# A change to a kernel

A Trainium2 kernel in raw Bass. Each change is traced through the code before it is run; then its result is given, and at the end why.

## The inputs

From the reference program:

~~~python
D_MODEL = 1024
BATCH = 1
SEQ = 1024
DEPTH = 1
DEC_BATCH = 1
DEC_SEQ = 64
PAST_LEN = 256
CHUNK = 64
HEAD_DIM = 64
QBLOCK = 128
EPS = 1e-6
A_HEADS = 4
B_HEADS = 4
B_KV_HEADS = 2
B_WINDOW = 128
B_PREV_CHUNKS = B_WINDOW // CHUNK
C_HEADS = 4
C_QK_DIM = HEAD_DIM // 2
D_HEADS = 4
D_PREV_CHUNKS = 8
D_BAND = D_PREV_CHUNKS * CHUNK
D_REL_CLIP = 128
T5_BUCKETS = 32
T5_MAX_DIST = 128
T5_HEADS = B_HEADS + C_HEADS
FFN_HIDDEN = -(-8 * D_MODEL // (3 * 256)) * 256
IN_SPLITS = (A_HEADS * HEAD_DIM, A_HEADS * HEAD_DIM, A_HEADS * HEAD_DIM,
             B_HEADS * HEAD_DIM, B_KV_HEADS * HEAD_DIM, B_KV_HEADS * HEAD_DIM,
             C_HEADS * HEAD_DIM, C_HEADS * HEAD_DIM, C_HEADS * HEAD_DIM,
             D_HEADS * HEAD_DIM, D_HEADS * HEAD_DIM, D_HEADS * HEAD_DIM)
IN_WIDTH = sum(IN_SPLITS)
MIX_WIDTH = (A_HEADS + B_HEADS + C_HEADS + D_HEADS) * HEAD_DIM
kernel_name = 'hybrid_stream_encoder_step'
F32 = jnp.float32
_drawn_inputs = setup_inputs
def setup_inputs(seed: int = 0) -> dict:
    key = jax.random.key(seed)
    ks = jax.random.split(key, 20)
    nrm = jax.random.normal
    lb = min(B_WINDOW, PAST_LEN)
    ld = min(D_BAND, PAST_LEN)
    return {
        'x_prompt': nrm(ks[0], (BATCH, SEQ, D_MODEL), F32),
        'x_sample': nrm(ks[1], (DEC_BATCH, DEC_SEQ, D_MODEL), F32),
        'cache_a_kv': nrm(ks[2], (DEPTH, DEC_BATCH, PAST_LEN, 2, A_HEADS, HEAD_DIM), F32),
        'cache_b_kv': nrm(ks[3], (DEPTH, DEC_BATCH, lb, 2, B_KV_HEADS, HEAD_DIM), F32),
        'cache_c_kv': nrm(ks[4], (DEPTH, DEC_BATCH, PAST_LEN, 2, C_HEADS, HEAD_DIM), F32),
        'cache_d_kv': nrm(ks[5], (DEPTH, DEC_BATCH, ld, 2, D_HEADS, HEAD_DIM), F32),
        'norm_attn_g': 1.0 + 0.02 * nrm(ks[6], (DEPTH, D_MODEL), F32),
        'w_in': nrm(ks[7], (DEPTH, D_MODEL, IN_WIDTH), F32) * D_MODEL ** -0.5,
        'w_out': nrm(ks[8], (DEPTH, MIX_WIDTH, D_MODEL), F32) * MIX_WIDTH ** -0.5,
        'b_sinks': 0.5 * nrm(ks[9], (DEPTH, B_HEADS), F32),
        'c_lambda': 0.1 * nrm(ks[10], (DEPTH, 4, C_QK_DIM), F32),
        'c_subln_g': 1.0 + 0.02 * nrm(ks[11], (DEPTH, HEAD_DIM), F32),
        'd_rel_bias': 0.1 * nrm(ks[12], (DEPTH, 2 * D_REL_CLIP + 1, D_HEADS), F32),
        't5_bias': 0.1 * nrm(ks[13], (T5_BUCKETS, T5_HEADS), F32),
        'norm_ffn_g': 1.0 + 0.02 * nrm(ks[14], (DEPTH, D_MODEL), F32),
        'w_gate': nrm(ks[15], (DEPTH, D_MODEL, FFN_HIDDEN), F32) * D_MODEL ** -0.5,
        'w_up': nrm(ks[16], (DEPTH, D_MODEL, FFN_HIDDEN), F32) * D_MODEL ** -0.5,
        'w_down': nrm(ks[17], (DEPTH, FFN_HIDDEN, D_MODEL), F32) * FFN_HIDDEN ** -0.5,
        'final_norm_g': 1.0 + 0.02 * nrm(ks[18], (D_MODEL,), F32),
    }
def setup_inputs(seed=0):
    import zlib
    import numpy as np
    out = dict(_drawn_inputs(seed))
    spreads = {}
    factors = {'norm_attn_g': 2.732,
     'b_sinks': 64.0,
     'c_lambda': 5.618,
     'c_subln_g': 6.926,
     'd_rel_bias': 8.0,
     'norm_ffn_g': 4.244,
     'final_norm_g': 8.433,
     'cache_a_kv': 2.687}
    for name, (base, spread) in spreads.items():
        noise = np.random.default_rng([zlib.crc32(name.encode()), seed]).standard_normal(out[name].shape)
        drawn = base * np.exp(spread * noise) if base else spread * noise
        out[name] = __import__('jax').numpy.asarray(drawn.astype(out[name].dtype))
    for name, factor in factors.items():
        out[name] = (out[name] * factor).astype(out[name].dtype)
    return out
~~~

## The kernel

This version passes the check below. Parts that the changes do not touch are left out, as marked.

~~~python
from contextlib import ExitStack
import numpy as np
import concourse.bass as bass
from concourse import mybir
F32 = mybir.dt.float32
F32R = mybir.dt.float32r
ALU = mybir.AluOpType
ACT = mybir.ActivationFunctionType
AX = mybir.AxisListType.X
P = 128
D_MODEL = 1024
SEQ = 1024
DEC = 64
PAST = 256
ROWS = SEQ + DEC
NT = 9
ND = D_MODEL // P
IN_WIDTH = 2816
NIN = IN_WIDTH // P
FFN = 2816
NF = FFN // P
CHUNKS = [(0, 384), (384, 384), (768, 320)]
EPS = 1e-6
NEG = -1e30
LAM_INIT = 0.2
STRIP = 384
QT = {"A": 0, "B": 6, "C": 10, "D": 16}
KTILE = {"A": 2, "B": 8, "C": 12, "D": 18}
K_TILES = [2, 3, 8, 12, 13, 18, 19]
V_TILES = [4, 5, 9, 14, 15, 20, 21]
KC = {"A": 0, "B": 2, "C": 3, "D": 5}
ROW_OFF = {"A": 0, "B": 256, "C": 384, "D": 640}
KV_W = 896
# ... lines 34 to 36 left out
def rows_of(j):
    return P if j < NT - 1 else DEC
# ... lines 39 to 41 left out
        self.rows = rows_of(i)
        own = PAST // P if i == SAMPLE else i
        self.first = max(0, own - REACH[mixer])
        self.past = own - self.first
        self.last_w = self.rows
        self.width = self.past * P + self.last_w
# ... lines 48 to 54 left out
        kv = head // 2 if mixer == "B" else head
# ... lines 56 to 69 left out
def build(nc, x_prompt, x_sample, cache_a, cache_b, cache_c, cache_d, norm_attn_g, w_in, w_out,
# ... lines 71 to 74 left out
    NJ, NU = len(jobs), len(units)
# ... lines 76 to 93 left out
    first_job = {m: next(j.n for j in jobs if j.mixer == m) for m in "ABCD"}
    first_unit = {m: unit_of[first_job[m]] for m in "ABCD"}
    p_batches = [n for key, n in sorted(batches.items(), key=lambda kv: kv[1]) if key[0] == "p"]
    p_index = {n: i for i, n in enumerate(p_batches)}
    with ExitStack() as ctx:
        def sem(name):
            return ctx.enter_context(nc.semaphore(name))
        def sb(name, shape, dt=F32, to=None):
            return (to or ctx).enter_context(nc.sbuf_tensor(name, shape, dt))
        acc = ctx.enter_context(nc.psum_tensor("acc", [P, 8 * 512], F32))
        def bank(b, width=512, rows=P, at=0):
            return acc[0:rows, b * 512 + at:b * 512 + at + width]
        ident = sb("ident", [P, P])
        gain_attn = sb("gain_attn", [P, ND])
        gain_ffn = sb("gain_ffn", [P, ND])
# ... lines 109 to 113 left out
        sinks = sb("sinks", [P, 4])
        lam = sb("lam", [P, 8])
# ... lines 116 to 123 stand in the diff
        xlo = sb("xlo", [P, ND, ROWS], F32R, x_split)
        x_split.close()
        r1 = ExitStack()
        v_rows = sb("v_rows", [P, NT, KV_W], F32, r1)
        v_cache = sb("v_cache", [P, 2, KV_W], F32, r1)
        kT_cache = sb("kT_cache", [P, 7, PAST], F32, r1)
# ... lines 130 to 135 stand in the diff
        v_cache_r = sb("v_cache_r", [P, 2, KV_W], F32R, r1r)
        kT_cache_r = sb("kT_cache_r", [P, 7, PAST], F32R, r1r)
        sb("over_bias", [P, 12, 2 * P], F32, r1r)
        kT_swap_r = sb("kT_swap_r", [P, ROWS + P], F32R, r1r)
# ... lines 140 to 143 left out
        hT = sb("hT", [P, NIN, ROWS], F32, r2)
# ... lines 145 to 161 left out
        x1 = sb("x1", [P, NT, D_MODEL], F32)
        p1 = ExitStack()
# ... lines 164 to 176 stand in the diff
        k_hi = sb("k_hi", [P, 2, ROWS + PAST], F32R, p3)
        v_hi = sb("v_hi", [P, NT + 2, 256], F32R, p3)
        o_rows = sb("o_rows", [P, 2, 256], F32, p3)
        probs_e = sb("probs_e", [P, 2, D_MODEL], F32, p3)
# ... lines 181 to 183 left out
        wo_hi = sb("wo_hi", [P, ND, D_MODEL], F32R, p4)
        p4.close()
        dn_hi = sb("dn_hi", [P, 2, D_MODEL], F32R)
# ... lines 187 to 199 stand in the diff
        pt_lo = [hT_r[:, 20 + s, 0:D_MODEL].rearrange("p (b q) -> p b q", q=P) for s in range(2)]
        WO_TILE = [2, 3, 4, 5, 8, 12, 0, 1]
        EARLY_WO = 6
        wo_raw = [hT[:, t, 0:D_MODEL] for t in WO_TILE]
        wo_lo = [hT_r[:, t, 0:D_MODEL] for t in WO_TILE]
# ... lines 205 to 211 stand in the diff
        ms_done = sem("ms_done")
        rstd_ready = sem("rstd_ready")
        xs_ready = sem("xs_ready")
        xt_ready = sem("xt_ready")
        xg_ready = sem("xg_ready")
        xhi_ready = sem("xhi_ready")
        xlo_ready = sem("xlo_ready")
        win_loaded = [sem(f"win_loaded{s}") for s in range(2)]
        win_hi_ready = sem("win_hi_ready")
        win_split = sem("win_split")
        proj_ready = sem("proj_ready")
        proj_copied = sem("proj_copied")
        cache_in = sem("cache_in")
        select_in = sem("select_in")
        strip_ready = sem("strip_ready")
        strip_col = sem("strip_col")
# ... lines 228 to 240 stand in the diff
        lam_exp = sem("lam_exp")
        scores_ready = sem("scores_ready")
# ... lines 243 to 245 left out
        keep_masked = sem("keep_masked")
# ... lines 247 to 256 left out
        pv_done = sem("pv_done")
# ... lines 258 to 275 left out
        xt2_ready = sem("xt2_ready")
        xg2_ready = sem("xg2_ready")
        xhi2_ready = sem("xhi2_ready")
        xlo2_ready = sem("xlo2_ready")
# ... lines 280 to 299 left out
        def x_dram(j):
            return xp[j] if j < NT - 1 else xsm
        win_v = w_in.rearrange("l (d p) e -> p (l d) e", p=P)
# ... lines 303 to 307 left out
        cache_v = {m: c.rearrange("l b t s h e -> (l b t) s (h e)") for m, c in caches.items()}
# ... lines 309 to 312 left out
        width = {"A": 256, "B": 128, "C": 256, "D": 256}
        def kv_target(m, j):
            if j == NT - 1:
                t = kv_sample[m]
                return t[t.shape[0] - DEC:t.shape[0]]
            t = kv_prompt[m]
            at = j * P - (SEQ - t.shape[0])
# ... lines 320 to 343 stand in the diff
                cols = slice(at, to)
                parts = [(hT[:, t + i, cols], q_hi[:, i, cols], hT_r[:, t + i, cols]) for i in range(2)]
                if m == "B":
                    return parts + [(hT[:, k, cols], k_hi[:, 0, cols], hT_r[:, k, cols]),
# ... lines 348 to 386 left out
        def wait_weights(eng, u):
            mixer = units[u][0].mixer
            if mixer == "A":
                eng.wait_ge(weights_ready, u + 1)
            elif mixer == "C":
                eng.wait_ge(combined, u + 1 - first_unit["C"])
            else:
                eng.wait_ge(exp_done, units[u][-1].n + 1)
# ... lines 395 to 399 left out
        a_jobs = sum(job.mixer == "A" for job in jobs)
        def slot_free(eng, n):
            if n >= 4:
# ... lines 403 to 423 stand in the diff
            with sp.Fori(0, NIN // 2 - 1) as i:
                for s in range(2):
# ... lines 426 to 471 stand in the diff
            for e in range(EARLY_WO):
                sp.dma_start(wo_raw[e], wout_v[:, e]).then_inc(wo_loaded[e], 16)
# ... lines 474 to 476 left out
            for j in range(NT):
                if j == 2:
                    sp.wait_ge(o_split, 3 * ND)
                sp.dma_start(x1[0:rows_of(j), j], x_dram(j)).then_inc(x1_loaded[j], 16)
            def load_ffn(i, s):
                if s < 4:
                    src = (wg_v, wu_v)[s % 2][:, :, bass.ds((i * 2 + s // 2) * P, P)]
                    dst = ffn_raw[:, RAW[s]].rearrange("p (d n) -> p d n", n=P)
                else:
                    src = wd_v[bass.ds((i * 2 + (s - 4)) * P, P), :]
                    dst = ffn_raw[:, RAW[s]]
                sp.dma_start(dst, src).then_inc(raw_loaded[s], 16)
# ... lines 489 to 501 left out
            sp.dma_start(gain_fin[:], bass.AP(final_norm_g.tensor, 0, [[0, P], [1, D_MODEL]]))\
                .then_inc(gain_fin_in, 16)
            ypr = y_prompt.rearrange("a (j p) d -> (a j) p d", p=P)
            for j in range(NT):
# ... lines 506 to 512 stand in the diff
        @block.tensor
        def _(pe):
            def split_product(out, a_hi, a_lo, b_hi, b_lo, first, last):
                pe.matmul(out, a_hi, b_hi, start=first, stop=False)
                pe.matmul(out, a_hi, b_lo, start=False, stop=False)
                return pe.matmul(out, a_lo, b_hi, start=False, stop=last)
            def turn_x(xs, ready, used, done, base):
                def tile(j):
                    n = rows_of(j)
                    pe.wait_ge(ready, j + 1)
                    for half in range(2):
                        t = 2 * j + half
                        if t >= 4:
                            pe.wait_ge(used, t - 3)
                        for q in range(4):
                            d = 4 * half + q
                            mm = pe.transpose(bank(base + t % 4, n, at=q * P),
                                              xs(j)[0:n, d * P:(d + 1) * P], ident[0:n, 0:n])
# ... lines 531 to 542 stand in the diff
                        pe.wait_ge(proj_copied, u_done * 3 + (3 * s + c - 2))
                    out = bank(4 + c, n)
                    for d in range(ND):
# ... lines 546 to 565 stand in the diff
                if kind in "kv":
                    j, _, tiles = info
# ... lines 568 to 586 stand in the diff
                if m == "B":
                    tile = int(job.head // 2 != job.head % 2)
                    low = kT_swap_r[p, 0:ROWS] if tile else hT_r[p, KTILE[m], :]
                    old = kT_swap_r[p, ROWS:ROWS + P] if tile else kT_cache_r[p, KC[m], P:PAST]
# ... lines 591 to 731 left out
        def batch_parts(u, b):
            job, n = units[u][0], batches[("p", u, b)]
            lo, hi = 4 * b, min(4 * b + 4, job.blocks)
            src = bank(4 + n % 2).rearrange("p (t q) -> p t q", q=P)
# ... lines 736 to 740 left out
        def _(act):
            def square(j, src, junk, col, done):
                n = rows_of(j)
                act.activation(junk[0:n], src[0:n], ACT.Square, accum_out=sumsq[0:n, col:col + 1])\
                    .then_inc(done, 1)
            def high_part(t, src, dst, ready, done):
                act.wait_ge(ready, t + 1)
                n = rows_of(t // 2)
                half = t % 2
# ... lines 750 to 789 stand in the diff
                src = acc[0:n, 2 * (job.n % 2) * 512:2 * (job.n % 2) * 512 + w]
                dst = prob_slot[job.n % 4][0:n, 0:w]
                if job.mixer == "A":
                    act.wait_ge(scores_ready, job.n + 1)
                    act.activation(dst, src, ACT.Sigmoid).then_inc(exp_done, 1)
                else:
                    if job.mixer == "B":
                        w += 1
                        src = acc[0:n, 2 * (job.n % 2) * 512:2 * (job.n % 2) * 512 + w]
                        dst = prob_slot[job.n % 4][0:n, 0:w]
                    act.wait_ge(max_ready, job.n + 1 - a_jobs)
                    act.activation(dst, src, ACT.Exp, scale=-1.0, bias=low_z[0:n, job.n:job.n + 1],
# ... lines 802 to 820 stand in the diff
                u = unit_at(r - NORM_LAG)
                if u is not None:
                    n = units[u][0].rows
                    act.wait_ge(pv_done, u + 1)
                    if u >= 2:
                        act.wait_ge(oT_turned, u - 1)
                    act.copy(oT_one[:, u % 2, 0:n], bank(6 + u % 2, n, 64)).then_inc(oT_copied, 1)
# ... lines 828 to 832 left out
                if u is not None:
                    for b in range(-(-units[u][0].blocks // 4)):
                        act.wait_ge(batch_ready, batches[("p", u, b)] + 1)
                        if b == 0 and u >= 2:
                            act.wait_ge(pv_done, u - 1)
# ... lines 838 to 869 left out
            act.wait_ge(xlo2_ready, 2 * NT)
# ... lines 871 to 879 left out
        def _(dve):
            steps = [0]
            def step(ins):
                steps[0] += 1
                ins.then_inc(vec_step, 1)
                dve.wait_ge(vec_step, steps[0])
            def scale_rows(j, src, dst, ready, col, done):
# ... lines 887 to 897 stand in the diff
                    .then_inc(done, 1)
            def split_raw(raw, hi, lo, hi_sem, hi_count, done):
                dve.tensor_copy(hi, raw).then_inc(hi_sem, 1)
                dve.wait_ge(hi_sem, hi_count)
                dve.tensor_tensor(lo, raw, hi.bitcast(F32), ALU.subtract).then_inc(done, 1)
            dve.memset(evac_scale[:], 1.0).then_inc(consts_ready, 1)
            dve.wait_ge(consts_ready, 1)
# ... lines 905 to 911 stand in the diff
                    dve.wait_ge(proj_ready, u * 3 - 3)
# ... lines 913 to 955 stand in the diff
            step(dve.tensor_tensor(lam[:, 4:5], lam[:, 3:4], lam[:, 2:3], ALU.subtract))
# ... lines 957 to 963 stand in the diff
                dve.wait_ge(scores_ready, job.n + 1)
# ... lines 965 to 970 stand in the diff
                if job.mixer == "D" and job.past == 4:
                    step(dve.memset(acc[64:P, base:base + 64], -NEG))
# ... lines 973 to 977 left out
                dve.tensor_tensor_reduce(s, s, bias[0:n, head, b0:b0 + near], 1.0, start, ALU.add, ALU.min,
                                         low_z[0:n, job.n:job.n + 1]).then_inc(max_ready, 1)
# ... lines 980 to 1035 left out
            for r in range(rounds):
# ... lines 1037 to 1046 left out
                if u is not None:
                    for b in range(-(-units[u][0].blocks // 4)):
                        dve.wait_ge(pt_hi_ready, p_index[batches[("p", u, b)]] + 1)
                        for src, to in batch_parts(u, b):
                            ins = dve.tensor_tensor(pt_lo[u % 2][to], src, pt_hi[u % 2][to].bitcast(F32), ALU.subtract)
# ... lines 1052 to 1080 left out
            for j in range(NT + 1):
                if j < NT:
                    n = rows_of(j)
                    dve.wait_ge(x1_loaded[j], 16)
                    for half in range(2):
# ... lines 1086 to 1089 left out
                        dve.wait_ge(mix_ready, t + 1)
                        part = x1[0:n, j, 512 * half:512 * half + 512]
                        dve.tensor_tensor(part, bank(t % 4, 512, n), part, ALU.add).then_inc(x1_added, 1)
# ... lines 1093 to 1099 stand in the diff
                if j == 0:
                    dve.wait_ge(gain_fin_in, 16)
                if j >= 2:
                    dve.wait_ge(y_stored[j % 2], 16 * (j // 2))
                dve.scalar_tensor_tensor(y_out[0:n, j % 2], x1[0:n, j], rstd[0:n, 2 * NT + j:2 * NT + j + 1],
                                         gain_fin[0:n], ALU.mult, ALU.mult).then_inc(y_ready, 1)
            def ffn(i, first, last):
                for q in range(6):
# ... lines 1108 to 1111 left out
                    dve.tensor_tensor(prod[:, q % 2, 0:n], bank(2 * (q % 2) + 1, n), silu[:, q % 2, 0:n],
                                      ALU.mult).then_inc(prod_done, 1)
# ... lines 1114 to 1145 left out
        def _(pool):
            pool.memset(ident[:], 0.0).then_inc(ident_ready, 1)
            pool.wait_ge(ident_ready, 1)
            pool.affine_select(out=ident[:], in_=ident[:], compare_op=ALU.not_equal, fill=1.0, base=0,
# ... lines 1150 to 1155 stand in the diff
                pool.wait_ge(sq, j + 1)
                pool.tensor_scalar(meansq[0:n, c], sumsq[0:n, c], 1.0 / D_MODEL, EPS, ALU.mult, ALU.add)\
                    .then_inc(ms, 1)
                pool.wait_ge(ms, j + 1)
                pool.tensor_tensor(rstd[0:n, c], meansq[0:n, c], minus_half[0:n, 0:1], ALU.pow).then_inc(done, 1)
            def low_part(t, src, hi, lo, hi_ready, done):
                n, half, j = rows_of(t // 2), t % 2, t // 2
                pool.wait_ge(hi_ready, t + 1)
                to = (slice(None), slice(4 * half, 4 * half + 4), slice(j * P, j * P + n))
                pool.tensor_tensor(lo[to], src.rearrange("p (q n) -> p q n", n=P)[:, :, 0:n],
                                   hi[to].bitcast(F32), ALU.subtract).then_inc(done, 1)
            for j in range(NT + 1):
                if j < NT:
# ... lines 1169 to 1180 stand in the diff
                    n = job.rows
                    pool.wait_ge(exp_done, r + 1)
                    own = prob_slot[r % 4][0:n, job.width - job.last_w:job.width]
                    pool.affine_select(out=own, in_=own, compare_op=ALU.is_gt, fill=1.0, base=0,
                                       pattern=[[-1, job.last_w]], channel_multiplier=1).then_inc(keep_masked, 1)
                if 1 <= r <= NJ and jobs[r - 1].mixer == "A":
# ... lines 1187 to 1190 left out
                    pool.tensor_tensor(prob_slot[(r - 1) % 4][0:n, 0:w], scan[:, D_MODEL - w + 1:D_MODEL + 1],
                                       scan[:, D_MODEL - w:D_MODEL], ALU.subtract).then_inc(weights_ready, 1)
# ... lines 1193 to 1215 left out
    rel = np.arange(STRIP - 1) - 255
# ... lines 1217 to 1242 left out
    args.append(nc.dram_tensor("strips_dram", (4, 3, STRIP), _mybir.dt.float32, kind="Internal").ap())
# ... lines 1244 to 1248 left out
~~~

## The check

Each version is built for the chip and then run in the instruction-level simulator with its race detector on. The run must end, and the outputs must be finite and agree with the reference within bounds. A version can fail by a data race, a semaphore race, a deadlock, NaN or inf, wrong values, a read of memory that it has not written, or a refusal by the build. The simulator fills memory that was never written with NaN and refuses most reads of bytes that still belong to an earlier tile. The race detector takes semaphore waits and drains, with what follows from them, as order. Queue order serves between TensorE's matmuls and transposes, except in the row-tile case below; on another engine it does not order a compute instruction's write after an earlier compute instruction's read, whatever the distance. It also counts as data races, when nothing orders them, two engines on one PSUM bank and 32-partition quadrant, reads included; two matmuls from different row tiles of one tiling mode into one bank and quadrant; and two Pool instructions in which different Q7 cores both read or both write the same 16 partitions, the cores being counted from each operand's start partition. A wait on an engine's compute instruction covers its earlier compute instructions. Most reads of SBUF or PSUM bytes last written under another tensor's name are refused, padding included.

## Change 1, to the kernel above

~~~diff
--- before.py
+++ after.py
@@ -116,8 +116,6 @@
         c_var = sb("c_var", [P, 12])
         lam_in = sb("lam_in", [P, 128])
         subln = sb("subln", [P, 64])
-        low_z = sb("low_z", [P, NJ])
-        row_sum = sb("row_sum", [P, NJ])
         row_inv = sb("row_inv", [P, NJ])
         x_split = ExitStack()
         xhi = sb("xhi", [P, ND, ROWS], F32R, x_split)
@@ -130,6 +128,8 @@
         bias = sb("bias", [P, 12, 2 * P], F32, r1)
         kT_swap = sb("kT_swap", [P, ROWS + P], F32, r1)
         probs_x = sb("probs_x", [P, D_MODEL], F32, r1)
+        low_z = sb("low_z", [P, NJ], F32, r1)
+        row_sum = sb("row_sum", [P, NJ], F32, r1)
         r1.close()
         r1r = ExitStack()
         v_rows_r = sb("v_rows_r", [P, NT, KV_W], F32R, r1r)
@@ -164,13 +164,12 @@
         win_raw = sb("win_raw", [P, 2, ND, P], F32, p1)
         win_hi = sb("win_hi", [P, 2, ND, P], F32R, p1)
         win_lo = sb("win_lo", [P, 2, ND, P], F32R, p1)
+        k_cache = sb("k_cache", [P, 2, KV_W], F32, p1)
+        bias_early = sb("bias_early", [P, 12, 2 * P], F32, p1)
         p1.close()
+        K_SLOTS = 6
         p2 = ExitStack()
-        k_cache = sb("k_cache", [P, 2, KV_W], F32, p2)
-        k_rows = sb("k_rows", [P, 2, KV_W], F32, p2)
-        select = sb("select", [P, 4, STRIP], F32, p2)
-        hankel = sb("hankel", [P, 12, 2 * P], F32, p2)
-        prep_room = sb("prep_room", [P, 1312], F32, p2)
+        k_rows = sb("k_rows", [P, K_SLOTS, KV_W], F32, p2)
         p2.close()
         p3 = ExitStack()
         q_hi = sb("q_hi", [P, 2, ROWS], F32R, p3)
@@ -187,13 +186,15 @@
         dn_lo = sb("dn_lo", [P, 2, D_MODEL], F32R)
         ffn_raw = sb("ffn_raw", [P, 6, D_MODEL], F32)
         RAW = [4, 5, 0, 1, 2, 3]
-        x_in = [hT[:, 19 + s, 0:D_MODEL] for s in range(3)]
-        xs1 = [hT[:, 17 + s, 0:D_MODEL] for s in range(2)]
-        xg1 = [hT[:, 16, 512 * s:512 * s + 512] for s in range(2)]
-        prep_space = prep_room[:]
-        strips = prep_space[0:4, 0:3 * STRIP].rearrange("h (g n) -> h g n", g=3)
-        flip = prep_space[:, 1152:1152 + P]
-        table = prep_space[:, 1280:1312].rearrange("p (c h) -> p c h", c=4)
+        x_in = [hT[:, 13 + j, 0:D_MODEL] for j in range(NT)]
+        xs1 = [hT[:, 9 + s, 0:D_MODEL] for s in range(3)]
+        xg1 = [hT[:, (8, 12)[s // 2], 512 * (s % 2):512 * (s % 2) + 512] for s in range(4)]
+        select = [hT[:, 1 + c, 0:STRIP] for c in range(4)]
+        strips = hT[0:4, 2:5, STRIP:2 * STRIP]
+        flip = hT[:, 1, STRIP:STRIP + P]
+        table = hT[:, 1, 512:544].rearrange("p (c h) -> p c h", c=4)
+        hankel = [hT[:, 5 + g, 0:D_MODEL] for g in range(3)]
+        SELECT_ROWS = (32, P, P, 1)
         prob_slot = [hT[:, 9, 0:D_MODEL], probs_x[:], probs_e[:, 0, :], probs_e[:, 1, :]]
         keep_scan = [hT[:, 4, 0:D_MODEL + 1], hT[:, 5, 0:D_MODEL + 1]]
         pt_hi = [hT_r[:, 14 + s, 0:D_MODEL].rearrange("p (b q) -> p b q", q=P) for s in range(2)]
@@ -205,7 +206,7 @@
         xs2 = hT[:, 10:12, 0:D_MODEL]
         xg2 = hT[:, 9, 0:D_MODEL].rearrange("p (s n) -> p s n", s=2)
         consts_in = sem("consts_in")
-        x_loaded = [sem(f"x_loaded{s}") for s in range(3)]
+        x_loaded = [sem(f"x_loaded{j}") for j in range(NT)]
         ident_ready = sem("ident_ready")
         consts_ready = sem("consts_ready")
         sq_done = sem("sq_done")
@@ -228,13 +229,17 @@
         strip_copied = sem("strip_copied")
         strips_out = sem("strips_out")
         hankel_in = sem("hankel_in")
+        flipped = sem("flipped")
         prep_ready = sem("prep_ready")
         prep_act = sem("prep_act")
         prep_dve = sem("prep_dve")
         flip_ready = sem("flip_ready")
         swap_in = sem("swap_in")
-        krow_out = [sem(f"krow_out{s}") for s in range(2)]
-        vrow_out = sem("vrow_out")
+        krow_out = [sem(f"krow_out{s}") for s in range(K_SLOTS)]
+        vrow_out = {m: sem(f"vrow_out_{m}") for m in "ABCD"}
+        vcache_in = sem("vcache_in")
+        bias_copied = sem("bias_copied")
+        bias_moved = sem("bias_moved")
         cache_moved = sem("cache_moved")
         bias_ready = sem("bias_ready")
         lam_step = sem("lam_step")
@@ -320,24 +325,37 @@
             return t[at:at + P] if at >= 0 else None
         N_KROW = [sum(kv_target(m, j) is not None for m in "ABCD") for j in range(NT)]
         block = ctx.enter_context(nc.Block())
-        N_CACHE_K = 7
-        N_BATCH_ROWS = 4 * NT
+        N_CACHE = 7
         prep = []
         n_eng = {"act": 0, "dve": 0}
         def add_prep(kind, info, engine):
             prep.append((kind, info, engine, n_eng[engine]))
             n_eng[engine] += 1
-        for j in range(NT):
-            for kind, tiles, engine in (("k", K_TILES, "act"), ("v", V_TILES, "dve")):
-                add_prep(kind, (j, 0, tiles[:4]), engine)
-                add_prep(kind, (j, 4, tiles[4:]), engine)
-        for b, lo, hi in ((0, 0, 2), (0, 3, 7), (1, 0, 4), (1, 4, 7)):
-            add_prep("c", (b, lo, hi), "act")
-        for pair in range(6):
-            add_prep("f", pair, "dve")
+        def add_rows(kind, tiles):
+            for j in range(NT):
+                add_prep(kind, (j, 0, tiles[:4]), "act")
+                add_prep(kind, (j, 4, tiles[4:]), "dve")
+        add_rows("k", K_TILES)
+        for (b, lo, hi), engine in zip(((0, 0, 2), (0, 3, 7), (1, 0, 4), (1, 4, 7)), ("act", "dve", "act", "dve")):
+            add_prep("c", (b, lo, hi), engine)
+        V_PREP = len(prep)
+        add_rows("v", V_TILES)
         def wait_prep(eng, n):
             _, _, engine, index = prep[n]
             eng.wait_ge(prep_act if engine == "act" else prep_dve, index + 1)
+        def copy_prep(eng, copy, n, kind, info, done):
+            eng.wait_ge(prep_ready, n + 1)
+            if kind == "c":
+                b, lo, hi = info
+                copy(kT_cache[:, lo:hi, b * P:(b + 1) * P],
+                     bank(n % 4, P * (hi - lo)).rearrange("p (k n) -> p k n", n=P)).then_inc(done, 1)
+                return
+            j, at, tiles = info
+            w, rows = P * len(tiles), rows_of(j)
+            if kind == "k" and j >= K_SLOTS:
+                eng.wait_ge(krow_out[j % K_SLOTS], 16 * N_KROW[j - K_SLOTS])
+            dst = k_rows[0:rows, j % K_SLOTS] if kind == "k" else v_rows[0:rows, j]
+            copy(dst[:, at * P:at * P + w], bank(n % 4, w, rows)).then_inc(done, 1)
         def qk_parts(m):
             t, k, c = QT[m], KTILE[m], KC[m]
             def cut(at, to):
@@ -403,21 +421,46 @@
                 eng.wait_ge(batch_ready, last_batch_of_unit[unit_of[n - 4]] + 1)
         @block.sync
         def _(sp):
-            sp.dma_start(x_in[0], x_dram(0)).then_inc(x_loaded[0], 16)
+            def load_x(j):
+                sp.dma_start(x_in[j][0:rows_of(j)], x_dram(j)).then_inc(x_loaded[j], 16)
+            def load_win(s):
+                sp.dma_start(win_raw[:, s], win_v[:, :, s * P:(s + 1) * P]).then_inc(win_loaded[s], 16)
+            load_x(0)
             sp.dma_start(gain_attn[:], norm_attn_g.rearrange("l (d p) -> p (l d)", p=P),
                          allow_slow_non_contiguous=True).then_inc(consts_in, 16)
-            for j in (1, 2):
-                sp.dma_start(x_in[j], x_dram(j)).then_inc(x_loaded[j], 16)
-            for s in range(2):
-                sp.dma_start(win_raw[:, s], win_v[:, :, s * P:(s + 1) * P]).then_inc(win_loaded[s], 16)
+            load_x(1)
+            load_x(2)
+            sp.dma_start(table[0:32, 0], t5_bias).then_inc(select_in, 16)
+            rel = d_rel_bias.rearrange("l r h -> (l r) h")
+            for c, n in ((0, P), (1, P), (2, 1)):
+                sp.dma_start(table[0:n, 1 + c, 0:4], rel[c * P:c * P + n]).then_inc(select_in, 16)
+            for c, n in enumerate(SELECT_ROWS):
+                sp.dma_start(select[c][0:n], bias_select[c, 0:n]).then_inc(select_in, 16)
+            load_win(0)
+            for j in range(3, NT):
+                load_x(j)
+            load_win(1)
             sp.dma_start(gain_ffn[:], norm_ffn_g.rearrange("l (d p) -> p (l d)", p=P),
                          allow_slow_non_contiguous=True).then_inc(consts_in, 16)
             sp.dma_start(sinks[:], bass.AP(b_sinks.tensor, 0, [[0, P], [1, 4]])).then_inc(consts_in, 16)
             sp.dma_start(subln[:], bass.AP(c_subln_g.tensor, 0, [[0, P], [1, 64]])).then_inc(consts_in, 16)
             sp.dma_start(lam_in[:], bass.AP(c_lambda.tensor, 0, [[0, P], [1, 128]])).then_inc(consts_in, 16)
-            for j in range(3, NT):
-                sp.wait_ge(xs_ready, j - 2)
-                sp.dma_start(x_in[j % 3][0:rows_of(j)], x_dram(j)).then_inc(x_loaded[j % 3], 16)
+            sp.wait_ge(strip_copied, 3)
+            sp.dma_start(strips_dram, strips).then_inc(strips_out, 16)
+            sp.wait_ge(strips_out, 16)
+            for g in range(3):
+                sp.dma_start(hankel[g].rearrange("p (h n) -> p h n", h=4),
+                             bass.AP(strips_dram.tensor, g * STRIP, [[1, P], [3 * STRIP, 4], [1, 2 * P]]))\
+                    .then_inc(hankel_in, 16)
+            def cached(which, kv, done):
+                for m in "ABCD":
+                    for b in range(2):
+                        if m == "B" and b == 0:
+                            continue
+                        rows = cache_v[m][0:P] if m == "B" else cache_v[m][b * P:(b + 1) * P]
+                        at = ROW_OFF[m]
+                        sp.dma_start(which[:, b, at:at + width[m]], rows[:, kv]).then_inc(done, 16)
+            cached(k_cache, 0, cache_in)
             for m in "BD":
                 kept = kv_sample[m].shape[0] - DEC
                 sp.dma_start(kv_sample[m][0:kept], cache_v[m][DEC:DEC + kept]).then_inc(cache_moved, 16)
@@ -426,46 +469,30 @@
                     sp.wait_ge(win_split, i * 2 + (s + 1))
                     sp.dma_start(win_raw[:, s], win_v[:, :, bass.ds((i * 2 + (2 + s)) * P, P)])\
                         .then_inc(win_loaded[s], 16)
-            sp.wait_ge(win_split, NIN)
-            sp.wait_ge(proj_ready, 3 * NIN)
-            for c in range(4):
-                sp.dma_start(select[:, c], bias_select[c]).then_inc(select_in, 16)
-            sp.dma_start(table[0:32, 0], t5_bias).then_inc(select_in, 16)
-            rel = d_rel_bias.rearrange("l r h -> (l r) h")
-            for c, n in ((0, P), (1, P), (2, 1)):
-                sp.dma_start(table[0:n, 1 + c, 0:4], rel[c * P:c * P + n]).then_inc(select_in, 16)
-            for m in "ABCD":
-                for b in range(2):
-                    if m == "B" and b == 0:
-                        continue
-                    rows = cache_v[m][0:P] if m == "B" else cache_v[m][b * P:(b + 1) * P]
-                    at = ROW_OFF[m]
-                    sp.dma_start(k_cache[:, b, at:at + width[m]], rows[:, 0]).then_inc(cache_in, 16)
-                    sp.dma_start(v_cache[:, b, at:at + width[m]], rows[:, 1]).then_inc(cache_in, 16)
-            sp.wait_ge(proj_copied, 3 * NIN)
-            for a, b in ((0, 64), (64, 0)):
-                sp.dma_start(kT_swap[a:a + 64, 0:ROWS], hT[b:b + 64, KTILE["B"], :]).then_inc(swap_in, 16)
-            sp.wait_ge(strip_copied, 3)
-            sp.dma_start(strips_dram, strips).then_inc(strips_out, 16)
-            sp.wait_ge(strips_out, 16)
-            for g in range(3):
-                sp.dma_start(hankel[:, 4 * g:4 * g + 4],
-                             bass.AP(strips_dram.tensor, g * STRIP, [[1, P], [3 * STRIP, 4], [1, 2 * P]]))\
-                    .then_inc(hankel_in, 16)
             for j in range(NT):
                 n = rows_of(j)
-                sp.wait_ge(prep_act, 2 * (j + 1))
-                sp.wait_ge(prep_dve, 2 * (j + 1))
+                wait_prep(sp, 2 * j)
+                wait_prep(sp, 2 * j + 1)
                 for m in "ABCD":
                     to = kv_target(m, j)
                     if to is not None:
                         at = ROW_OFF[m]
-                        sp.dma_start(to[:, 0], k_rows[0:n, j % 2, at:at + width[m]]).then_inc(krow_out[j % 2], 16)
-                        sp.dma_start(to[:, 1], v_rows[0:n, j, at:at + width[m]]).then_inc(vrow_out, 16)
-            sp.wait_ge(prep_act, n_eng["act"])
-            for a, b in ((0, 64), (64, 0)):
-                sp.dma_start(kT_swap[a:a + 64, ROWS:ROWS + P], kT_cache[b:b + 64, KC["B"], P:2 * P])\
-                    .then_inc(swap_in, 16)
+                        sp.dma_start(to[:, 0], k_rows[0:n, j % K_SLOTS, at:at + width[m]])\
+                            .then_inc(krow_out[j % K_SLOTS], 16)
+            for m in "ABCD":
+                for j in range(NT):
+                    to = kv_target(m, j)
+                    if to is not None:
+                        wait_prep(sp, V_PREP + 2 * j)
+                        wait_prep(sp, V_PREP + 2 * j + 1)
+                        at = ROW_OFF[m]
+                        sp.dma_start(to[:, 1], v_rows[0:rows_of(j), j, at:at + width[m]]).then_inc(vrow_out[m], 16)
+                if m == "A":
+                    cached(v_cache, 1, vcache_in)
+                    for a, b in ((0, 64), (64, 0)):
+                        sp.dma_start(kT_swap[a:a + 64, 0:ROWS], hT[b:b + 64, KTILE["B"], :]).then_inc(swap_in, 16)
+                        sp.dma_start(kT_swap[a:a + 64, ROWS:ROWS + P], kT_cache[b:b + 64, KC["B"], P:2 * P])\
+                            .then_inc(swap_in, 16)
             sp.wait_ge(exp_done, first_job["D"])
             sp.wait_ge(batch_ready, last_batch_of_unit[first_unit["D"] - 1] + 1)
             sp.wait_ge(out_done, first_unit["D"])
@@ -506,7 +533,6 @@
                 sp.wait_ge(y_ready, j + 1)
                 to = ypr[j] if j < NT - 1 else y_sample.rearrange("a p d -> (a p) d")
                 sp.dma_start(to, y_out[0:rows_of(j), j % 2]).then_inc(y_stored[j % 2], 16)
-            sp.wait_ge(vrow_out, 16 * sum(N_KROW))
             sp.wait_ge(cache_moved, 32)
             sp.wait_ge(y_stored[0], 16 * 5)
             sp.wait_ge(y_stored[1], 16 * 4)
@@ -531,12 +557,11 @@
                         mm.then_inc(done, 1)
                 return tile
             pe.wait_ge(ident_ready, 2)
-            first_turn = turn_x(lambda j: xs1[j % 2], xs_ready, xg_ready, xt_ready, 0)
-            for j in range(NT):
-                first_turn(j)
-            def project(u_done, s, first):
+            first_turn = turn_x(lambda j: xs1[j % 3], xs_ready, xg_ready, xt_ready, 0)
+            def project(u_done, s, first, chunks=range(3)):
                 pe.wait_ge(win_split, u_done + (s + 1))
-                for c, (at, n) in enumerate(CHUNKS):
+                for c in chunks:
+                    at, n = CHUNKS[c]
                     if first and s == 0:
                         pe.wait_ge(xlo_ready, (6, 12, 18)[c])
                     if not (first and s == 0):
@@ -546,20 +571,46 @@
                         mm = split_product(out, win_hi[:, s, d], win_lo[:, s, d],
                                            xhi[:, d, at:at + n], xlo[:, d, at:at + n], d == 0, d == ND - 1)
                     mm.then_inc(proj_ready, 1)
-            for s in range(2):
-                project(0, s, True)
+            def strip(g):
+                if g:
+                    pe.wait_ge(strip_copied, g)
+                for c in ((0,), (0,), (1, 2, 3))[g]:
+                    n = SELECT_ROWS[c]
+                    mm = pe.matmul(bank(7, STRIP, 4), table[0:n, c, (0, 4, 0)[g]:(4, 8, 4)[g]], select[c][0:n],
+                                   start=c < 2, stop=c in (0, 3))
+                mm.then_inc(strip_ready, 1)
+            def flip_bias(k):
+                if k:
+                    pe.wait_ge(bias_copied, k)
+                pe.matmul(bank(7), flip, hankel[k // 2][:, 512 * (k % 2):512 * (k % 2) + 512],
+                          start=True, stop=True).then_inc(flipped, 1)
+            for j in range(3):
+                first_turn(j)
+            pe.wait_ge(select_in, 16 * 8)
+            strip(0)
+            first_turn(3)
+            strip(1)
+            project(0, 0, True, [0])
+            first_turn(4)
+            strip(2)
+            first_turn(5)
+            first_turn(6)
+            project(0, 0, True, [1])
+            pe.wait_ge(flip_ready, 2)
+            pe.wait_ge(hankel_in, 48)
+            flip_bias(0)
+            first_turn(7)
+            flip_bias(1)
+            first_turn(8)
+            flip_bias(2)
+            project(0, 0, True, [2])
+            for k in range(3, 6):
+                flip_bias(k)
+            project(0, 1, True)
             with pe.Fori(1, NIN // 2) as i:
                 for s in range(2):
                     project(i * 2, s, False)
-            pe.wait_ge(select_in, 16 * 8)
             pe.wait_ge(proj_copied, 3 * NIN)
-            for g in range(2):
-                pe.matmul(bank(4 + g, STRIP, 4), table[0:32, 0, 4 * g:4 * g + 4], select[0:32, 0],
-                          start=True, stop=True).then_inc(strip_ready, 1)
-            for c, n in ((0, P), (1, P), (2, 1)):
-                mm = pe.matmul(bank(6, STRIP, 4), table[0:n, 1 + c, 0:4], select[0:n, 1 + c],
-                               start=c == 0, stop=c == 2)
-            mm.then_inc(strip_ready, 1)
             for n, (kind, info, _, _) in enumerate(prep):
                 if n >= 4:
                     wait_prep(pe, n - 4)
@@ -568,19 +619,14 @@
                     for t, tile in enumerate(tiles):
                         mm = pe.transpose(bank(n % 4, P, rows_of(j), t * P),
                                           hT[:, tile, j * P:j * P + rows_of(j)], ident[:])
-                elif kind == "c":
+                else:
                     b, lo, hi = info
-                    pe.wait_ge(cache_in, 16 * 2 * N_CACHE_K)
+                    pe.wait_ge(cache_in, 16 * N_CACHE)
                     for t, k in enumerate(range(lo, hi)):
                         mm = pe.transpose(bank(n % 4, P, at=t * P), k_cache[:, b, k * P:(k + 1) * P], ident[:])
-                else:
-                    pe.wait_ge(hankel_in, 48)
-                    pe.wait_ge(flip_ready, 2)
-                    mm = pe.matmul(bank(n % 4), flip, hankel[:, 2 * info:2 * info + 2], start=True, stop=True)
                 mm.then_inc(prep_ready, 1)
             for n in range(len(prep) - 4, len(prep)):
                 wait_prep(pe, n)
-            pe.wait_ge(strip_copied, 3)
             def keys(job):
                 p = slice(job.p0, job.p0 + job.dim)
                 m, tile = job.mixer, job.head // 2
@@ -750,40 +796,37 @@
                 j = t // 2
                 act.copy(dst[:, 4 * half:4 * half + 4, j * P:j * P + n],
                          src.rearrange("p (q n) -> p q n", n=P)[:, :, 0:n]).then_inc(done, 1)
+            def copy_bias(k):
+                act.wait_ge(flipped, k + 1)
+                act.copy(bias_early[:, 2 * k:2 * k + 2], bank(7).rearrange("p (h n) -> p h n", n=2 * P))\
+                    .then_inc(bias_copied, 1)
             for j in range(NT + 1):
                 if j < NT:
-                    act.wait_ge(x_loaded[j % 3], 16 * (j // 3 + 1))
-                    if j >= 2:
-                        act.wait_ge(xt_ready, 2 * (j - 1))
-                    square(j, x_in[j % 3], xs1[j % 2], j, sq_done)
+                    act.wait_ge(x_loaded[j], 16)
+                    if j >= 3:
+                        act.wait_ge(xt_ready, 2 * (j - 2))
+                    square(j, x_in[j], xs1[j % 3], j, sq_done)
                 if j:
                     for t in (2 * j - 2, 2 * j - 1):
-                        high_part(t, xg1[t % 2], xhi, xg_ready, xhi_ready)
-            act.wait_ge(consts_ready, 2)
+                        high_part(t, xg1[t % 4], xhi, xg_ready, xhi_ready)
+                if j >= 7:
+                    copy_bias(j - 7)
             def copy_proj(u, s):
                 for c, (at, n) in enumerate(CHUNKS):
                     act.wait_ge(proj_ready, u * 3 + (c + 1))
                     act.activation(hT[:, bass.ds(u, 1), at:at + n], bank(4 + c, n).rearrange("p (o n) -> p o n", o=1),
                                    ACT.Identity, scale=evac_scale[:, bass.ds(u, 1)]).then_inc(proj_copied, 1)
-            with act.Fori(0, NIN) as u:
+            act.wait_ge(consts_ready, 2)
+            copy_proj(0, 0)
+            for k in range(3, 6):
+                copy_bias(k)
+            with act.Fori(1, NIN) as u:
                 copy_proj(u, 0)
             act.wait_ge(lam_step, 2)
             act.activation(lam[:, 2:4], lam[:, 0:2], ACT.Exp).then_inc(lam_exp, 1)
             for n, (kind, info, engine, _) in enumerate(prep):
-                if engine != "act":
-                    continue
-                act.wait_ge(prep_ready, n + 1)
-                if kind == "k":
-                    j, at, tiles = info
-                    if j >= 2 and at == 0:
-                        act.wait_ge(krow_out[j % 2], 16 * sum(N_KROW[j % 2:j:2]))
-                    w = P * len(tiles)
-                    act.copy(k_rows[0:rows_of(j), j % 2, at * P:at * P + w], bank(n % 4, w, rows_of(j)))\
-                        .then_inc(prep_act, 1)
-                else:
-                    b, lo, hi = info
-                    act.copy(kT_cache[:, lo:hi, b * P:(b + 1) * P],
-                             bank(n % 4, P * (hi - lo)).rearrange("p (k n) -> p k n", n=P)).then_inc(prep_act, 1)
+                if engine == "act":
+                    copy_prep(act, act.copy, n, kind, info, prep_act)
             def probabilities(job):
                 slot_free(act, job.n)
                 w, n = job.width, job.rows
@@ -802,19 +845,24 @@
                                    accum_out=row_sum[0:n, job.n:job.n + 1]).then_inc(exp_done, 1)
             def high_qk(m, at, to):
                 if at == 0:
-                    act.wait_ge(scores_ready, first_job[m])
+                    if m != "A":
+                        act.wait_ge(scores_ready, first_job[m])
+                    if m == "B":
+                        act.wait_ge(swap_in, 64)
                 for src, high, _ in qk_parts(m)[at:to]:
                     act.copy(high, src).then_inc(qk_hi_ready, 1)
             def high_v(m, at, to):
                 if at == 0:
-                    act.wait_ge(pv_done, first_unit[m])
+                    if m != "A":
+                        act.wait_ge(pv_done, first_unit[m])
+                    act.wait_ge(vrow_out[m], 16 * sum(kv_target(m, j) is not None for j in range(NT)))
+                    act.wait_ge(vcache_in, 16 * N_CACHE)
                 for src, high, _ in v_parts(m)[at:to]:
                     act.copy(high, src).then_inc(v_hi_ready, 1)
             act.wait_ge(prep_dve, n_eng["dve"])
-            for slot in range(2):
-                act.wait_ge(krow_out[slot], 16 * sum(N_KROW[slot::2]))
-            act.wait_ge(vrow_out, 16 * sum(N_KROW))
-            act.wait_ge(swap_in, 64)
+            act.wait_ge(bias_moved, 1)
+            for slot in range(K_SLOTS):
+                act.wait_ge(krow_out[slot], 16 * sum(N_KROW[slot::K_SLOTS]))
             for r in range(rounds):
                 for kind, m, at, to in splits_at(r):
                     (high_qk if kind == "qk" else high_v)(m, at, to)
@@ -887,11 +935,11 @@
                 n = rows_of(j)
                 dve.wait_ge(ready, j + 1)
                 dve.tensor_scalar(dst[0:n], src[0:n], rstd[0:n, col:col + 1], None, ALU.mult).then_inc(done, 1)
-            def gain(t, base, gains, dst, ready, hi_ready, lo_ready, done):
+            def gain(t, base, gains, dst, slots, ready, lo_ready, done):
                 n, half = rows_of(t // 2), t % 2
                 dve.wait_ge(ready, t + 1)
-                if t >= 2:
-                    dve.wait_ge(lo_ready, t - 1)
+                if t >= slots:
+                    dve.wait_ge(lo_ready, t - slots + 1)
                 src = bank(base + t % 4).rearrange("p (q n) -> p q n", n=P)[:, :, 0:n]
                 g = gains[:, 4 * half:4 * half + 4].rearrange("p (q o) -> p q o", o=1).to_broadcast([P, 4, n])
                 dve.tensor_tensor(dst.rearrange("p (q n) -> p q n", n=P)[:, :, 0:n], src, g, ALU.mult)\
@@ -905,7 +953,15 @@
             for m, s in (("A", 64), ("B", 64), ("C", 32), ("D", 64)):
                 ins = dve.memset(evac_scale[:, QT[m]:QT[m] + 2], -s ** -0.5)
             ins.then_inc(consts_ready, 1)
-            dve.wait_ge(consts_in, 80)
+            def copy_strip(g):
+                dve.wait_ge(strip_ready, g + 1)
+                src = bank(7, STRIP, 4)
+                if g == 0:
+                    dve.tensor_scalar(strips[:, g], src, -1.0, None, ALU.mult).then_inc(strip_copied, 1)
+                    return
+                step(dve.tensor_copy(c_var[0:4, g:g + 1], bank(7, 1, 4)))
+                dve.tensor_scalar(strips[:, g], src, c_var[0:4, g:g + 1], -1.0, ALU.subtract, ALU.mult)\
+                    .then_inc(strip_copied, 1)
             def split_win(u, s, first):
                 dve.wait_ge(win_loaded[s], (u - s) * 8 + 16)
                 if not first:
@@ -913,43 +969,25 @@
                 split_raw(win_raw[:, s], win_hi[:, s], win_lo[:, s], win_hi_ready, u + 1, win_split)
             for j in range(NT + 1):
                 if j < NT:
-                    scale_rows(j, x_in[j % 3], xs1[j % 2], rstd_ready, j, xs_ready)
+                    scale_rows(j, x_in[j], xs1[j % 3], rstd_ready, j, xs_ready)
                 if j:
                     for t in (2 * j - 2, 2 * j - 1):
-                        gain(t, 0, gain_attn, xg1[t % 2], xt_ready, xhi_ready, xlo_ready, xg_ready)
-                if j in (1, 2):
-                    split_win(j - 1, j - 1, True)
+                        gain(t, 0, gain_attn, xg1[t % 4], 4, xt_ready, xlo_ready, xg_ready)
+                if j in (3, 4, 5):
+                    copy_strip(j - 3)
+                if j in (2, 6):
+                    split_win(j // 4, j // 4, True)
             with dve.Fori(1, NIN // 2) as i:
                 for s in range(2):
                     split_win(i * 2 + s, s, False)
-            for g in range(3):
-                dve.wait_ge(strip_ready, g + 1)
-                if g == 0:
-                    dve.tensor_scalar(strips[:, g], bank(4, STRIP, 4), -1.0, None, ALU.mult).then_inc(strip_copied, 1)
-                else:
-                    step(dve.tensor_copy(c_var[0:4, 0:1], bank(4 + g, 1, 4)))
-                    dve.tensor_scalar(strips[:, g], bank(4 + g, STRIP, 4), c_var[0:4, 0:1], -1.0, ALU.subtract, ALU.mult)\
-                        .then_inc(strip_copied, 1)
-                    dve.wait_ge(strip_copied, g + 1)
+            dve.wait_ge(consts_in, 80)
             for k in range(2):
                 a, b = lam_in[:, 64 * k:64 * k + 32], lam_in[:, 64 * k + 32:64 * k + 64]
                 step(dve.tensor_tensor(a, a, b, ALU.mult))
                 dve.tensor_reduce(lam[:, k:k + 1], a, AX, ALU.add).then_inc(lam_step, 1)
             for n, (kind, info, engine, _) in enumerate(prep):
-                if engine != "dve":
-                    continue
-                dve.wait_ge(prep_ready, n + 1)
-                if kind == "v":
-                    j, at, tiles = info
-                    w = P * len(tiles)
-                    dve.tensor_copy(v_rows[0:rows_of(j), j, at * P:at * P + w], bank(n % 4, w, rows_of(j)))\
-                        .then_inc(prep_dve, 1)
-                else:
-                    dve.tensor_copy(bias[:, 2 * info:2 * info + 2], bank(n % 4).rearrange("p (h n) -> p h n", n=2 * P))\
-                        .then_inc(prep_dve, 1)
-            dve.wait_ge(prep_dve, n_eng["dve"])
-            dve.memset(bias[0:64, :, P + 64:2 * P], -NEG).then_inc(bias_ready, 1)
-            dve.memset(bias[64:P, 0:4, 0:64], -NEG).then_inc(bias_ready, 1)
+                if engine == "dve":
+                    copy_prep(dve, dve.tensor_copy, n, kind, info, prep_dve)
             for s in range(2):
                 step(dve.memset(keep_scan[s][:, D_MODEL:D_MODEL + 1], 1.0))
             dve.wait_ge(lam_exp, 1)
@@ -957,7 +995,6 @@
             step(dve.tensor_scalar(lam[:, 5:6], lam[:, 4:5], LAM_INIT, None, ALU.subtract))
             step(dve.tensor_scalar(subln[:], subln[:], 1.0 - LAM_INIT, None, ALU.mult))
             step(dve.tensor_scalar(sinks[:], sinks[:], -1.0, None, ALU.mult))
-            dve.wait_ge(bias_ready, 2)
             def maximum(job):
                 n, w = job.rows, job.width
                 base = 2 * (job.n % 2) * 512
@@ -965,6 +1002,8 @@
                 near = min(w, P + job.last_w)
                 head = 4 * "BCD".index(job.mixer) + job.head
                 start = 3e38
+                if job.n == first_job["B"]:
+                    dve.wait_ge(bias_ready, 2)
                 if job.mixer == "B":
                     start = sinks[0:n, job.head:job.head + 1]
                     dve.tensor_copy(acc[0:n, base + w:base + w + 1], start)
@@ -1093,7 +1132,7 @@
                     scale_rows(j, x1[:, j], xs2[:, j % 2], rstd2_ready, NT + j, xs2_ready)
                 if j:
                     for t in (2 * j - 2, 2 * j - 1):
-                        gain(t, 4, gain_ffn, xg2[:, t % 2], xt2_ready, xhi2_ready, xlo2_ready, xg2_ready)
+                        gain(t, 4, gain_ffn, xg2[:, t % 2], 2, xt2_ready, xlo2_ready, xg2_ready)
             def final(j):
                 n = rows_of(j)
                 dve.wait_ge(rstd3_ready, j + 1)
@@ -1150,6 +1189,10 @@
                                pattern=[[-1, P]], channel_multiplier=1).then_inc(ident_ready, 1)
             pool.memset(minus_half[:], -0.5).then_inc(ident_ready, 1)
             pool.wait_ge(ident_ready, 3)
+            pool.memset(flip, 0.0).then_inc(flip_ready, 1)
+            pool.wait_ge(flip_ready, 1)
+            pool.affine_select(out=flip, in_=flip, compare_op=ALU.not_equal, fill=1.0, base=1 - P,
+                               pattern=[[1, P]], channel_multiplier=1).then_inc(flip_ready, 1)
             def inverse_root(j, base, sq, ms, done):
                 n = rows_of(j)
                 c = slice(base + j, base + j + 1)
@@ -1169,12 +1212,14 @@
                     inverse_root(j, 0, sq_done, ms_done, rstd_ready)
                 if j:
                     for t in (2 * j - 2, 2 * j - 1):
-                        low_part(t, xg1[t % 2], xhi, xlo, xhi_ready, xlo_ready)
+                        low_part(t, xg1[t % 4], xhi, xlo, xhi_ready, xlo_ready)
+            pool.wait_ge(bias_copied, 6)
             pool.wait_ge(proj_ready, 3 * NIN)
-            pool.memset(flip, 0.0).then_inc(flip_ready, 1)
-            pool.wait_ge(flip_ready, 1)
-            pool.affine_select(out=flip, in_=flip, compare_op=ALU.not_equal, fill=1.0, base=1 - P,
-                               pattern=[[1, P]], channel_multiplier=1).then_inc(flip_ready, 1)
+            pool.tensor_copy(bias[:], bias_early[:]).then_inc(bias_moved, 1)
+            pool.wait_ge(bias_moved, 1)
+            pool.memset(bias[0:64, :, P + 64:2 * P], -NEG).then_inc(bias_ready, 1)
+            pool.memset(bias[64:P, 0:4, 0:64], -NEG).then_inc(bias_ready, 1)
+            pool.wait_ge(bias_ready, 2)
             for r in range(rounds):
                 if r < NJ and jobs[r].mixer == "A":
                     job = jobs[r]
~~~

### Trace

1. Hunks in order.
- Allocation: `low_z` and `row_sum` move into `r1`, over `xhi`/`xlo`. `k_cache` and `bias_early` join `p1`; `k_rows` gets 6 slots in `p2`.
- Views: `x_in` is hT tiles 13..21, `xs1` 9..11, `xg1` 8 and 12, `select` 1..4, `strips` tiles 2..4 columns 384:768, `flip` and `table` tile 1, `hankel` 5..7.
- Semaphores: nine `x_loaded`, `flipped`, six `krow_out`, `vrow_out` per mixer, `vcache_in`, `bias_copied`, `bias_moved`.
- Prep list: k rows, cache, v rows, split over ACT and DVE.
- SP: x, table and select loads come first, then strips, hankel and k cache; v stores are grouped by mixer.
- PE: turns, strips, projections and flips interleave, with bank 7 for strips and flips.
- ACT: `copy_bias`, a peeled `copy_proj(0, 0)`, new waits before the splits.
- DVE: `gain` takes `slots`, `copy_strip` goes into the first loop, and `dve.wait_ge(consts_in, 80)` moves from before that loop to after it.
- Pool: `flip` is made early; `bias` is copied and masked there.

2. Space in `r1`. v_rows 32256, v_cache 7168, kT_cache 7168, bias 12288, kT_swap 4864 and probs_x 4096 give 67840 bytes. The `x_split` region is 2 * 34816 = 69632. With up to 180 jobs (NJ is in left-out lines) the two new tensors add 1440, giving 69280, which fits inside. `p1` is 24576 + 7168 + 12288 = 44032. The base beneath it is in left-out lines, so that total cannot be formed.

3. Do the hT views collide? Tile 1 holds select 0:384, flip 384:512 and table 512:544. Strips use columns 384:768 of tiles 2..4, beside selects at 0:384. These are disjoint. The peeled `copy_proj(0, 0)` writes tile 0, which holds nothing else. Tile 1 is written by `copy_proj(1)`, after ACT has passed `flipped` 6 in `copy_bias(5)`, so the flip reads are over. `proj_ready` 4 follows `xlo_ready` 18, which covers the readers of xs1 and xg1.

4. Slots in the first loop. `square` at j=3 writes xs1[0] after `xt_ready` 2, the two halves of tile 0; j=8 waits for 12, the halves up to tile 5, whose slot is 2. `gain` at t=4 waits for `xlo_ready` 1, and Pool's low part waits for the high part, so both readers of slot 0 are done. t=17 waits for 14, covering t=13. These orders hold.

5. Does the new interleave deadlock? DVE at j=3 needs `strip_ready` 1; PE issues strip(0) after turn 2, needing xs 3, xg 2 and the `select_in` loads. Turn 3 needs xs 4, issued before `copy_strip(0)`. `project(0, 0, [0])` needs `xlo_ready` 6, from gains 4 and 5 at j=3, and `win_split` 1 from j=2. strip(2) needs `strip_copied` 2 from j=4. Turn 6 needs xs 7 from j=6, after `copy_strip(2)`. flip_bias(0) needs hankel, which SP issues after `strip_copied` 3. flip_bias(1) needs ACT's copy at j=7; turn 8 needs square 8, after that copy. flip_bias(3) needs copy 2 at j=9, and flip 4 needs copy 3, which follows `copy_proj(0, 0)` and chunks already issued. No cycle appears.

6. Bank 7: strip(g) waits for `strip_copied` g; flip_bias(0) is behind hankel and hence `strip_copied` 3; later ones wait for `bias_copied` k. Projections use banks 4..6 and turns 0..3. No conflict is found.

7. The moved wait. Who orders the read of `gain_attn`? The writer is `sp.dma_start(gain_attn[:], ...)` with `.then_inc(consts_in, 16)`. The reader is DVE's `gain(t, 0, gain_attn, xg1[t % 4], 4, ...)`, first at j=1, t=0. Inside `gain`, `dve.wait_ge(ready, t + 1)` waits for `xt_ready`; the `lo_ready` wait starts at t=4.

8. Following `xt_ready` 1 back: PE turn 0 waits for `ident_ready` and `xs_ready` 1; `scale_rows` waits for `rstd_ready` 1; Pool waits for `sq_done` 1; ACT waits for `x_loaded[0]` 16. None of these carries `consts_in`. DVE's own earlier waits are `consts_ready`, which is its memset semaphore and not `consts_in`.

9. Could another DMA's completion cover it? `x_loaded[1]`, `win_loaded[0]` and `select_in` belong to DMAs issued after the gain load on the same SP queue. The Trainium skill, on its DMA page, says completion is not FIFO per issuing engine and that same-queue DMAs are not ordered; only the full count of a DMA's own semaphore shows its data landed. SP itself never waits on `consts_in`. All 18 first-loop gains therefore read `gain_attn` before `dve.wait_ge(consts_in, 80)`. The DMA write and the DVE read have no order.

10. Would it be seen as something else first? The small load has the time of x load, square, root, scale and transpose to land, so its values are probably there. The race exists whatever the timing, because no wait joins the two.

11. Remaining places. k_rows (6 * 3584 = 21504 bytes) stays inside the old win buffers, below k_cache at 24576. At j=6 its slot waits for `krow_out[0]` 16*N_KROW[0]. `cache_in` is 7 loads, awaited as 112. Pool's bias copy waits for `bias_copied` 6 and `proj_ready` 66, so both bias_early and the xhi/xlo bytes are ready. ACT waits for `bias_moved` 1 before probs_e reuses bias_early's room, and for `swap_in` 64 before B's splits. `c_var[0:4, g:g + 1]` uses separate columns with a `step` between write and read. These close.

12. Weighing: the unordered read of `gain_attn` is met in the first `gain`, on every schedule. Reading unwritten bytes would need a late load and is only possible; the space total under `p1` stays unseen. The forecast is a data race between the gain DMA and the Vector engine.

Verdict before the run: it fails with a data race (chance of passing: 4 in 100).

### Result

The version passed the check.

## Why change 1 passed

A near version failed with a data race:

~~~text
RaceCondition: Serialization hazard (Pool instruction with Q7 core 0 writing SBUF partitions 64-79 then Pool instruction with Q7 core 4 writing SBUF partitions 64-79): the earlier instruction is Pool instruction #49 and engine Pool is only synchronized with Pool instructions through #47 when the current instruction issues; two Q7 cores both reading, or both writing, the same 16 SBUF partitions at the same time can corrupt data and hang the Pool engine (seen on trn2 hardware). Make the Pool engine wait for the earlier instruction's completion before it issues the current one.
Earlier instruction:
[cut]
~~~

From that version to this one:

~~~diff
--- before.py
+++ after.py
@@ -1220,4 +1220,5 @@
             pool.memset(bias[0:64, :, P + 64:2 * P], -NEG).then_inc(bias_ready, 1)
             pool.memset(bias[64:P, 0:4, 0:64], -NEG).then_inc(bias_ready, 1)
+            pool.wait_ge(bias_ready, 2)
             for r in range(rounds):
                 if r < NJ and jobs[r].mixer == "A":
~~~

The easiest place to break is the new Pool block. `pool.memset(bias[64:P, 0:4, 0:64], -NEG)` starts at partition 64, so Q7 core 0 writes partitions 64-79. The next Pool compute instruction is likely the `affine_select` on `own`, which starts at partition 0, so core 4 writes those partitions. `pool.wait_ge(exp_done, r + 1)` does not cover the memset: ACT waits for `bias_moved`, and DVE waits for `bias_ready` only at `first_job["B"]`, after the A jobs.

The added `pool.wait_ge(bias_ready, 2)` makes Pool wait for both memsets. Without it the message reports core 0, then core 4, writing partitions 64-79, with Pool synchronized only through #47. That fits `bias_moved` as the last wait and #49 as the second memset; this numbering is likely, not printed. The two memsets cover disjoint partitions. The rule is in the message.

The moved `consts_in` wait also holds. DVE runs `scale_rows` for j=1 before gain t=0, which leads through `rstd_ready` 2 and `sq_done` 2 to `x_loaded[1]` 16. That DMA follows the gain load on the SP queue. The DMA page says each engine's increment lands after every earlier write of that engine. Both transfers have a 128-partition slowest dim, so both likely use all 16 engines. That the checker accepts this order is inferred from the pass.

On a chip. No chip run of this version is shown, and a pass in the simulator leaves that open.

The trace in hindsight. The forecast was wrong. Steps 8 and 9 failed. Step 8 followed `xt_ready` 1 to `x_loaded[0]` only and passed over DVE's own order: at j=1 `scale_rows(j, x_in[j], xs1[j % 3], rstd_ready, j, xs_ready)` comes before the gains, so `x_loaded[1]` is already behind them. The printed SP order puts the gain load before `load_x(1)`.

Step 9 named that DMA but dismissed it with "not FIFO per issuing engine". The page's counterexample is a later k = 1 DMA after a k = 16 one. The engine counts were never worked out, nor was the strongly ordered increment applied. Step 10's "no wait joins the two" is false for the same reason, since the wait for `x_loaded[1]` joins them, and step 12's "on every schedule" fell with it.

Step 11 judged Pool's block by its copy alone, through `bias_copied`, `proj_ready` and `bias_moved`, and never looked at the two memsets. No step set the memset's start partition 64 against the next Pool instruction's start 0, though the check states how cores are counted.

To carry over. When masking moves to Pool, compare start partitions of neighbouring Pool instructions and find the completion wait between them. When a DMA's own wait moves later, count the engines of a later awaited DMA on that queue before calling a race.
